# A change to a kernel

A Trainium2 kernel in raw Bass. Each change is traced through the code before it is run; then its result is given, and at the end why.

## The inputs

From the reference program:

~~~python
D_MODEL = 1024
BATCH = 1
SEQ = 256
DEPTH = 2
N_A_LAYERS = max(1, DEPTH // 2)
N_B_LAYERS = DEPTH - N_A_LAYERS
D_RNN = 1536
N_RNN_BLOCKS = 16
RNN_BLOCK = D_RNN // N_RNN_BLOCKS
CONV_WIDTH = 4
RGLRU_C = 8.0
D_FF = -(-8 * D_MODEL // (3 * 256)) * 256
N_HEADS = 16
N_KV_GROUPS = 4
HEADS_PER_GROUP = N_HEADS // N_KV_GROUPS
D_QK = 96
D_V = 64
ROPE_DIMS = D_QK // 4
ROPE_THETA = 500000.0
CMP_BLOCK = 32
CMP_STRIDE = 16
CMP_HIDDEN = 256
SEL_BLOCK = 64
SEL_TOPK = 8
WINDOW = 512
Q_BLOCK = 128
N_BRANCH = 3
EPS = 1e-6
DEPTH_2 = 1
CHUNK = 64
N_PREV_CHUNKS = 8
BAND = (N_PREV_CHUNKS + 1) * CHUNK
HEAD_DIM = 64
H_A = 8
H_B = 4
V_DIM_B = 2 * HEAD_DIM
W_A = H_A * HEAD_DIM
QK_B = H_B * 2 * HEAD_DIM
W_B = H_B * V_DIM_B
REL_CLIP = 128
N_REL = 2 * REL_CLIP + 1
ROT_DIM = HEAD_DIM // 4
D_FF_2 = 4 * D_MODEL
LN_EPS = 1e-5
RMS_EPS = 1e-5
NEG_INF = -1e30
DEEPNORM_ALPHA = (2.0 * DEPTH_2) ** 0.25
DEEPNORM_BETA = (8.0 * DEPTH_2) ** -0.25
N_GATES = 2
def setup_inputs(seed=0):
    out = dict(first_inputs(seed))
    for name, value in second_inputs(seed + 1).items():
        if name != "x":
            out[name + "_2"] = value
    return out
def setup_inputs(seed=0):
    import zlib
    import numpy as np
    out = dict(_drawn_inputs(seed))
    spreads = {}
    factors = {'norm_g': 3.971,
     'a_conv_b': 3.758,
     'a_b_ra': 8.0,
     'a_b_ix': 8.0,
     'kv_norm_g': 8.0,
     'cmp_pos_k': 8.0,
     'cmp_pos_v': 12.178,
     'b_gate_bias': 52.41,
     'b_gate_2': 6.33,
     'rel_bias_2': 2.995,
     'lambda_q1_2': 8.0,
     'lambda_k1_2': 8.0,
     'lambda_q2_2': 46.568,
     'lambda_k2_2': 36.936,
     'subln_g_2': 5.672,
     'ln1_b_2': 2.708,
     'ln2_b_2': 2.798}
    for name, (base, spread) in spreads.items():
        noise = np.random.default_rng([zlib.crc32(name.encode()), seed]).standard_normal(out[name].shape)
        drawn = base * np.exp(spread * noise) if base else spread * noise
        out[name] = __import__('jax').numpy.asarray(drawn.astype(out[name].dtype))
    for name, factor in factors.items():
        out[name] = (out[name] * factor).astype(out[name].dtype)
    return out
~~~

## The kernel

This version passes the check below. Parts that the changes do not touch are left out, as marked.

~~~python
from contextlib import ExitStack
import numpy as np
import concourse.bass as bass
from concourse import mybir
from concourse.alu_op_type import AluOpType as ALU
ACT = mybir.ActivationFunctionType
AX_X = mybir.AxisListType.X
F32 = mybir.dt.float32
F32R = mybir.dt.float32r
BF16 = mybir.dt.bfloat16
I32 = mybir.dt.int32
P = 128
S = 256
# ... lines 14 to 64 left out
SIGNALS = (
    "rounded", "low_done", "unit_used", "gates_zeroed",
    "half_set", "consts_cast", "added", "squared", "stat_done", "rstd_done", "zn_act", "zn_dve",
# ... lines 68 to 83 left out
def build(nc, a, out):
    with ExitStack() as top:
# ... lines 86 to 89 left out
        sig = {name: semaphore(name) for name in SIGNALS}
# ... lines 91 to 109 left out
        work = sb("work", [P, 4, 512], F32)
# ... lines 111 to 113 left out
        causal_b = sb("causal_b", [P, P], BF16)
        chunk_b = sb("chunk_b", [P, P], BF16)
        ident_b = sb("ident_b", [P, P], BF16)
# ... lines 117 to 122 left out
        banks = [top.enter_context(nc.psum_tensor(f"bank{i}", [P, 512], F32)) for i in range(8)]
# ... lines 124 to 280 left out
        BANK_ORDER = (4, 5, 6, 7, 0, 1, 2, 3)
# ... lines 282 to 288 left out
        def rnn_bank(x_):
            return BANK_ORDER[(x_ + 1) % 8]
# ... lines 291 to 300 left out
        for i in range(NS1 + 4):
            r = REST_AT.get(i, 0)
# ... lines 303 to 306 left out
            if i >= 4 and steps[i - 4][2] == 3:
                t, g, _ = steps[i - 4]
# ... lines 309 to 314 left out
        for i in range(-1, NS1):
# ... lines 316 to 318 left out
            r = REST_AT.get(i, -1)
# ... lines 320 to 325 left out
        b7_before = {use: b7_uses[x_ - 1][1] for x_, (use, _) in enumerate(b7_uses) if x_}
# ... lines 327 to 348 left out
            zeroed = 0
            for u, (kind, src) in enumerate(units):
                slot = u % N_RAW
                if u >= N_RAW:
                    sp.wait_ge(sig["low_done"], u - N_RAW + 1)
                if kind == "gates":
                    zeroed += 1
                    sp.wait_ge(sig["gates_zeroed"], zeroed)
                    for dst, piece in gate_pieces(src, raw[slot]):
                        sp.dma_start(dst, piece).then_inc(raw_landed[slot], 16)
                else:
                    p_, k_, n_ = src.shape
                    dst = raw[slot][0:p_, 0:k_ * n_].rearrange("p (k n) -> p k n", n=n_)
                    sp.dma_start(dst, src).then_inc(raw_landed[slot], 16)
            for t in range(NT):
                for n in range(2):
                    sp.wait_ge(sig["out_ready"], 2 * t + n + 1)
                    sp.dma_start(out[0, P * t:P * (t + 1), 512 * n:512 * n + 512],
                                 xres[:, t, 512 * n:512 * n + 512]).then_inc(s_out, 16)
            sp.wait_ge(s_out, 16 * 2 * NT)
        def gpsimd_program(pool):
            pool.memset(half[:, :], -0.5).then_inc(sig["half_set"], 1)
            def root(i):
                for t in range(NT):
                    if i == 0 and t == 0:
                        pool.wait_ge(sig["half_set"], 1)
                    pool.wait_ge(sig["stat_done"], 2 * i + t + 1)
                    pool.tensor_tensor(rstd[:, t:t + 1], stat[:, 4 + t:5 + t], half[:, 0:1],
                                       ALU.pow).then_inc(sig["rstd_done"], 1)
            root(0)
            pool.memset(xb[:, :, 0:CONV - 1], 0.0).then_inc(sig["zero_pad"], 1)
            for u, (kind, src) in enumerate(units):
                if kind == "gates":
                    pool.wait_ge(sig["low_done"], u - N_RAW + 1)
                    pool.memset(raw[u % N_RAW][:, :], 0.0).then_inc(sig["gates_zeroed"], 1)
            root(1)
            pool.wait_ge(sig["added"], 4)
            pool.dma_start(gb[:, :], a["gate_bias"]).then_inc(s_gb1, 16)
            pool.dma_start(w2k[:, :, :], a["cmp_w2_k"].rearrange("(m p) n -> p m n", p=P)).then_inc(s_w2, 16)
            pool.dma_start(w2v[:, :, :], a["cmp_w2_v"].rearrange("(m p) n -> p m n", p=P)).then_inc(s_w2, 16)
            pool.dma_start(pos_k[:, :], a["pos_k"]).then_inc(s_w2, 16)
            pool.dma_start(pos_v[:, :], a["pos_v"]).then_inc(s_w2, 16)
            root(2)
            pool.wait_ge(sig["keys_act"], 2)
            pool.wait_ge(sig["keys_dve"], 2)
            pool.memset(kv[:, :, 0:2 * 4 * DV], 0.0).then_inc(sig["vc_zero"], 1)
            pc = work_f[:, 1024:2048].rearrange("p (t h c) -> p t h c", t=NT, h=H1)
            pool.wait_ge(sig["bv_split"], 2)
            pool.memset(pc[:, :, :, NC:32], 0.0).then_inc(sig["pc_zero"], 1)
            root(3)
            pool.wait_ge(sig["added"], 12)
            pool.dma_start(bc[:, 0, :], a["final_g"][None, :].to_broadcast([P, D])).then_inc(s_fg, 16)
            pool.dma_start(pos_i[:, :], a["positions"]).then_inc(s_b2, 16)
            for i, nm in enumerate(("lambda_q1_2", "lambda_k1_2", "lambda_q2_2", "lambda_k2_2")):
                pool.dma_start(lamv[:, i, :], a[nm][0:1, :].to_broadcast([P, HD])).then_inc(s_b2, 16)
            pool.dma_start(subg[:, :], a["subln_g_2"][0:1, :].to_broadcast([P, 2 * HD])).then_inc(s_b2, 16)
            pool.dma_start(bias_e[:, :, :], a["rel_rows"]).then_inc(s_b2, 16)
            root(4)
            for t in range(NT):
                pool.wait_ge(sig["ob_var"], t + 1)
                pool.tensor_tensor(sbv[:, t, 1, :], sbv[:, t, 0, :], half[:, 0:HB], ALU.pow).then_inc(sig["ob_rstd"], 1)
            pool.wait_ge(sig["x2_ready"], 1)
            for i, nm in enumerate(("ln1_g_2", "ln1_b_2")):
                pool.dma_start(bc[:, i, :], a[nm][0:1, :].to_broadcast([P, D])).then_inc(s_ln1, 16)
            root(5)
            pool.wait_ge(sig["x3_done"], 2)
            for i, nm in enumerate(("ln2_g_2", "ln2_b_2")):
                pool.dma_start(bc[:, i, :], a[nm][0:1, :].to_broadcast([P, D])).then_inc(s_ln2, 16)
            root(6)
        def tensor_program(pe):
            def mm(out_, lhs, rhs, start, stop):
                return pe.matmul(out_, lhs, rhs, start=start, stop=stop, skip_group_check=True)
            def tr(out_, x, n=P):
                return pe.transpose(out_, x, ident[0:n, 0:n])
            def take(key):
                u = U[key]
                pe.wait_ge(sig["low_done"], u + 1)
                return whi[u % N_SPLIT], wlo[u % N_SPLIT]
            def three(out_, stat_, mov, cols_s, cols_m, start, stop):
                (sh, sl), (mh_, ml_) = stat_, mov
# ... lines 429 to 434 stand in the diff
                    for k in range(nk):
                        last = k == nk - 1
                        if xt is not None:
                            pe.wait_ge(sig["xt_lo"], xt + k + 1)
                        m = three(banks[bank][:, off:off + S], wv, (srch, srcl),
                                  lambda w: w[:, k, P * j:P * (j + 1)], lambda x: x[:, k, :], k == 0, last)
                    xt = None
                return m
            def accumulate(i, hi, lo, lh, ll, c0, first, last):
                wh, wl = (x[:, :].rearrange("p (k n) -> p k n", n=D) for x in (hi, lo))
                for t in range(NT):
                    for ns in (((0,), (1,)) if last else ((0, 1),)):
                        for j in range(2):
                            st, en = first and j == 0, last and j == 1
                            xh, xl = (x[:, c0 + j, P * t:P * (t + 1)] for x in (lh, ll))
                            for n in ns:
                                mm(banks[2 * t + n][:, :], xh, wh[:, j, 512 * n:512 * n + 512], st, False)
                            for n in ns:
                                mm(banks[2 * t + n][:, :], xh, wl[:, j, 512 * n:512 * n + 512], False, False)
                            for n in ns:
                                m = mm(banks[2 * t + n][:, :], xl, wh[:, j, 512 * n:512 * n + 512], False, en)
                        if last and (t, ns) != (1, (1,)):
                            m.then_inc(sig["acc_done"], 1)
# ... lines 458 to 463 stand in the diff
                    if i == 0 and t == 0:
                        pe.wait_ge(s_cst, 16)
                    if i == 7:
                        pe.wait_ge(sig["x3_done"], t + 1)
                    for k in range(KD):
                        if acc is not None and t == 0 and k >= 6:
                            pe.wait_ge(sig["added"], 4 * acc + 2 + k - 6 + 1)
                        m = tr(banks[BANK_ORDER[k]][:, P * t:P * (t + 1)], src[:, t, P * k:P * (k + 1)])
                        if t == NT - 1:
                            m.then_inc(sig["turned"], 1)
            def ffn(f, n, gated, xt):
                nb = n // FB
                g0 = (0, 11, 22)[f]
                for b in range(nb + 1):
                    s = b % 2
                    if b < nb:
                        bg, bu = 4 + 2 * s, 5 + 2 * s
                        hi, lo = take(("gate", f, b))
                        if b >= 2:
                            pe.wait_ge(sig["act_gate"], g0 + b - 1)
                        project_T(hi, lo, bg, xth, xtl, xt=xt if b == 0 else None).then_inc(sig["unit_used"], 1)
                        if gated:
                            hi, lo = take(("up", f, b))
                            if b >= 2:
                                pe.wait_ge(sig["h_made"], g0 + b - 1)
                            project_T(hi, lo, bu, xth, xtl).then_inc(sig["unit_used"], 1)
                    if b:
                        hi, lo = take(("down", f, b - 1))
                        pe.wait_ge(sig["h_split"], g0 + b)
                        accumulate((1, 3, 5)[f], hi, lo, hth[(b - 1) % 2], htl[(b - 1) % 2], 0, b == 1, b == nb)
            to_T(0, zn)
            for x_, (kind, n, j) in enumerate(rnn_uses):
                bank = rnn_bank(x_)
                if kind == "g":
                    if j == 0:
                        hi, lo = take((kind, n))
                        pe.wait_ge(sig["xc_ready"], (3 * n + 2) // 2 + 1)
                    if x_ >= 8:
                        pe.wait_ge(*rnn_freed(x_ - 8))
                    for mtx in range(2):
                        ins = [i for i in range(3) if (i, j) in tiles]
                        for i in ins:
                            col = 896 * mtx + P * tiles[(i, j)]
                            m = three(banks[bank][:, S * mtx:S * (mtx + 1)], (hi, lo), (ch, cl),
                                      lambda w: w[:, col:col + P], lambda x: x[:, 3 * n + i, :],
                                      i == ins[0], i == ins[-1])
                    m.then_inc(sig["unit_used"] if j == 2 else sig["gates_done"], 1)
                    continue
                hi, lo = take((kind, n))
                if x_ == 0:
                    pe.wait_ge(sig["xt_lo"], 2)
                elif x_ >= 8:
                    pe.wait_ge(*rnn_freed(x_ - 8))
                project_T(hi, lo, bank, xth, xtl, xt=0 if x_ == 0 else None).then_inc(sig["unit_used"], 1)
            for u6 in range(6):
                hi, lo = take(("rnn_out", u6))
                if u6 == 0:
                    for b in range(4):
                        pe.wait_ge(*rnn_last[b])
                pe.wait_ge(sig["p_ready"], u6 + 1)
                accumulate(0, hi, lo, ch, cl, 2 * u6, u6 == 0, u6 == 5)
            for b in range(4, 8):
                pe.wait_ge(*rnn_last[b])
            to_T(1, zn, acc=0)
            ffn(0, FF1, True, KD)
            to_T(2, zn, acc=1)
            def project_pieces(s_, key, xh, xl, w, banks_, waits):
                for hf in range(2):
                    hi, lo = take((*key, hf))
                    wh, wl = (x[:, 0:4 * w].rearrange("p (k n) -> p k n", n=w) for x in (hi, lo))
                    for t, bk in enumerate(banks_):
                        o = banks[bk][:, 0:w]
                        if hf == 0:
                            pe.wait_ge(*waits[t])
                        for k in range(4):
                            kk = 4 * hf + k
                            if s_ == 0 and t == 0:
                                pe.wait_ge(sig["xt_lo"], 2 * KD + kk + 1)
                            lhs = [x[:, kk, P * t:P * (t + 1)] for x in (xh, xl)]
                            mm(o, lhs[0], wh[:, k, :], kk == 0, False)
                            mm(o, lhs[0], wl[:, k, :], False, False)
                            m = mm(o, lhs[1], wh[:, k, :], False, kk == KD - 1)
# ... lines 546 to 554 left out
            def kv_slab(s_):
                for _ in project_pieces(s_, ("kv", s_), xth, xtl, min(512, KV - 512 * s_),
                                        (4 + 2 * (s_ % 2), 5 + 2 * (s_ % 2)), slab_waits(s_)):
                    pass
            def keys_T(off, n_out, waits, bks, twice=False):
                for g, bk in zip((0, 2), bks):
# ... lines 561 to 563 left out
                    for j in range(2):
                        for t in range(NT):
# ... lines 566 to 568 left out
                            if twice:
                                m = mm(at(dh), src, ident, True, True)
# ... lines 571 to 583 left out
            def hidden(n):
# ... lines 585 to 594 left out
                for j in range(8):
# ... lines 596 to 601 left out
                    mm(o, bh, wh[0:r_, j, :], st, False)
                    mm(o, bh, wl[0:r_, j, :], False, False)
                    m = mm(o, bl, wh[0:r_, j, :], False, en)
# ... lines 605 to 619 left out
            def heads_T(t, g, bank, signal):
                for j in range(4):
                    h = 4 * g + j
                    m = tr(banks[bank][0:DQK, P * j:P * (j + 1)], q[:, t, DQK * h:DQK * (h + 1)])
# ... lines 624 to 631 left out
            def scores_c(g, slots):
                for t, slot in enumerate(slots):
# ... lines 634 to 636 left out
                    for j in range(4):
                        col = (t * H1 + 4 * g + j) * NC
                        m = mm(banks[sc_bank][:, col:col + NC], qT[slot][:, j, :], kcT[:, NC * g:NC * (g + 1)], True,
# ... lines 640 to 656 left out
            for h_ in range(2):
                m = mm(banks[1][0:DQK, 0:G1 * NC], w2k[:, h_, :], hidT[:, 0, h_, :], h_ == 0, h_ == 1)
# ... lines 659 to 675 left out
            for p4 in range(4):
                ps_ = slice(32 * p4, 32 * p4 + NC)
                for g in range(G1):
                    for h_ in range(2):
                        m = mm(banks[2][ps_, DV * g:DV * (g + 1)], hidT[:, 1, h_, NC * g:NC * (g + 1)], w2v[:, h_, :],
# ... lines 681 to 683 left out
            def rest(r):
# ... lines 685 to 704 left out
                elif r >= 13:
# ... lines 706 to 709 left out
                    for g in (g0, g0 + 1):
                        m = mm(banks[7][:, 256 * (g - g0):256 * (g - g0 + 1)], pcT[:, t, g, :],
                               vcs[g // 2][:, g % 2, :, :].rearrange("p j v -> p (j v)"), True, True)
                    m.then_inc(sig["valued_c"], 1)
            def load_group(k):
                t, g, _ = steps[4 * k]
# ... lines 716 to 721 left out
            def scores(i):
# ... lines 723 to 731 left out
                if i == 0:
                    pe.wait_ge(sig["keys_act"], 4)
                    pe.wait_ge(sig["keys_dve"], 4)
                    pe.wait_ge(sig["consts_cast"], 1)
                o = banks[bk][:, 0:2 * nk].rearrange("p (b s) -> p b s", b=2)
                mm(o, qT[slot][:, j, :], kT[:, g, :, 0:nk], True, False)
                mm(o[:, :, nk - P:nk], ident_b[:, :], causal_b[:, None, :].to_broadcast([P, 2, P]), False,
# ... lines 739 to 752 left out
            def values1(i):
# ... lines 754 to 764 left out
                for b_, off in enumerate((off_vs, off_vw)):
                    o = banks[bk][:, DV * (2 * j + b_):DV * (2 * j + b_ + 1)]
                    for x_ in range(t + 1):
                        m = mm(o, pT[i % NB1][:, P * ((t + 1) * b_ + x_):P * ((t + 1) * b_ + x_ + 1)],
# ... lines 769 to 782 left out
            for t in range(NT):
                pe.wait_ge(sig["o_added"], max(o_at[(t, g)] for g in range(G1)))
                for k in range(KD):
                    if t == 0 and BANK_ORDER[k] in (0, 1):
                        pe.wait_ge(sig["o_added"], len(o_adds))
                    m = tr(banks[BANK_ORDER[k]][:, P * t:P * (t + 1)], o1[:, t, P * k:P * (k + 1)])
# ... lines 789 to 806 left out
            for _ in slab2(7):
# ... lines 808 to 819 left out
            def slabs_b():
                yield from slab2(8)
                for n_, _ in enumerate(slab2(9)):
# ... lines 823 to 825 left out
                for n_, _ in enumerate(slab2(10)):
# ... lines 827 to 829 left out
            def gates_b(c):
                u8, j = c // 2, c % 2
                hi, lo = take(("gates2", u8))
                bank = gate2_bank(c)
# ... lines 834 to 841 left out
                m = project_T(hi, lo, bank, xth, xtl, chunks=(j,), offs=(0,))
                m.then_inc(sig["unit_used"] if j else sig["gate2_done"], 1)
            def scores2(i):
                kind, h, t = steps2[i]
                nk = P * (t + 1)
                if kind == "a":
# ... lines 848 to 854 left out
                    mm(banks[bk][:, 0:nk], qaT[r0:r0 + HD, h // 2, P * t:P * (t + 1)],
# ... lines 856 to 859 left out
                for s2 in range(2):
                    r0 = HD * s2
                    o = banks[s2_banks(i)[s2]][:, 0:nk]
                    mm(o, qbT[r0:r0 + HD, h, P * t:P * (t + 1)], kbT[r0:r0 + HD, h, 0:nk], True, False)
                for s2 in range(2):
                    m = mm(banks[s2_banks(i)[s2]][:, nk - P:nk], ident_b[:, :], chunk_b[:, :], False, True)
# ... lines 866 to 879 left out
            def values2(i):
# ... lines 881 to 891 left out
                for x_ in range(t + 1):
                    m = mm(banks[bk][:, w * h:w * (h + 1)], pT2[i % NB2][:, P * x_:P * (x_ + 1)],
# ... lines 894 to 911 left out
            for t in range(NT):
                for k in range(KD):
                    if t == 0 and k == 0:
                        pe.wait_ge(sig["ob_ready"], 4)
                    if t == 0 and BANK_ORDER[k] in (7, 0, 1):
                        pe.wait_ge(sig["gate2_sig"], {7: 16, 0: 14, 1: 15}[BANK_ORDER[k]])
                    m = tr(banks[BANK_ORDER[k]][:, P * t:P * (t + 1)], ob[:, t, P * k:P * (k + 1)])
                    if t == NT - 1:
                        m.then_inc(sig["turned"], 1)
            for c0 in range(2):
                for x_ in range(2):
                    hi, lo = take(("branch", c0, x_))
                    ks_ = slice(4 * x_, 4 * x_ + 4)
                    for j in range(4):
                        bank = 4 * c0 + j
# ... lines 927 to 931 left out
                        m = project_T(hi, lo, bank, xth[:, ks_, :], xtl[:, ks_, :], 4, 512, (j,), (S * x_,),
# ... lines 933 to 944 left out
        def scalar_program(act):
# ... lines 946 to 974 left out
            def evac_T(i, *dsts):
                for k in range(KD):
                    act.wait_ge(sig["turned"], KD * i + k + 1)
                    for n_, (hi, gain) in enumerate(dsts):
                        ps = banks[BANK_ORDER[k]][:, 0:S]
# ... lines 980 to 1020 left out
            def input_pair(n):
                take_and_finish(("x", n))
                bank = rnn_bank(rnn_place[("x", n, 0)])
                pair = slice(2 * n, 2 * n + 2)
                act.wait_ge(sig["unit_used"], U[("x", n)] + 1)
                act.copy(xb[:, pair, CONV - 1:CONV - 1 + S],
                         banks[bank][:, :].rearrange("p (c s) -> p c s", c=2)).then_inc(sig["xb_made"], 1)
# ... lines 1028 to 1034 left out
            def y_pair(n):
                take_and_finish(("y", n))
                bank = rnn_bank(rnn_place[("y", n, 0)])
                act.wait_ge(sig["unit_used"], U[("y", n)] + 1)
                act.wait_ge(sig["xc_ready"], n + 1)
                fn(yy[:, 2 * n:2 * n + 2, :], banks[bank][:, :].rearrange("p (c s) -> p c s", c=2),
                   ACT.Gelu_apprx_tanh).then_inc(sig["gelu"], 1)
            def gate_group(g):
                take_and_finish(("g", g))
                for j in range(3):
                    c = 3 * g + j
                    bank = rnn_bank(rnn_place[("g", g, j)])
# ... lines 1047 to 1050 left out
                    fn(rr[:, c, :], banks[bank][:, 0:S], ACT.Sigmoid, bias=v_("bra", c)).then_inc(sig["sig_r"], 1)
                    fn(ii[:, c, :], banks[bank][:, S:2 * S], ACT.Sigmoid, bias=v_("bix", c)).then_inc(sig["sig_i"], 1)
# ... lines 1053 to 1158 left out
            def load_c(g, bank, slot):
# ... lines 1160 to 1162 left out
                act.copy(qT[slot][:, :, :],
                         banks[bank][0:DQK, :].rearrange("p (h s) -> p h s", h=4)).then_inc(sig["headsc_act"], 1)
# ... lines 1165 to 1271 left out
            for _ in slab2(7, va, 1.0):
# ... lines 1273 to 1330 left out
            for k in range(KD):
                act.wait_ge(sig["turned"], 6 * KD + k + 1)
                ps = banks[BANK_ORDER[k]][:, 0:S]
# ... lines 1334 to 1347 left out
        def vector_program(dve):
# ... lines 1349 to 1384 left out
            def evac_T(i, *dsts):
                for k in range(KD):
                    dve.wait_ge(sig["xt_hi"], KD * i + k + 1)
                    for hi, lo, gain, signal in dsts:
                        ps, h = banks[BANK_ORDER[k]][:, 0:S], hi[:, k, :].bitcast(F32)
# ... lines 1390 to 1420 left out
            dve.tensor_copy(causal_b[:, :], c_("causal", P))
            dve.tensor_copy(chunk_b[:, :], c_("chunk", P))
            dve.tensor_copy(ident_b[:, :], c_("ident", P)).then_inc(sig["consts_cast"], 1)
# ... lines 1424 to 1539 left out
            def rope(x, n_heads, rot, tc, ts_):
                h2 = rot // 2
                bc_ = lambda tab, lo_, hi_: tab[:, :, None, lo_:hi_].to_broadcast([P, NT, n_heads, hi_ - lo_])
# ... lines 1543 to 1571 left out
            for hf in range(2):
                ls = slice(CS * hf, CS * hf + CS)
                for g in range(G1):
                    m = tt(sum_k[:, g, :, ls], kl[:, g, hf:hf + NC, :],
                           pos_k[:, None, ls].to_broadcast([DQK, NC, CS]), ALU.add)
# ... lines 1577 to 1587 left out
            for odd in range(2):
                ps_ = slice(DV * odd, DV * odd + DV)
                for hf in range(2):
                    ks_ = slice(CS // 2 * hf, CS // 2 * hf + CS // 2)
                    for g in range(G1):
                        m = tt(sum_v[ps_, g, :, ks_], vl[ps_, g, hf:hf + NC, :, odd],
                               pos_v[ps_, None, ks_].to_broadcast([DV, NC, CS // 2]), ALU.add)
# ... lines 1595 to 1620 left out
            def load_c(g, bank, slot):
# ... lines 1622 to 1624 left out
                dve.tensor_copy(qT[slot][:, :, :],
                                banks[bank][0:DQK, :].rearrange("p (h s) -> p h s",
# ... lines 1627 to 1664 left out
            mk = lambda name: c_(name, NT * NC).rearrange("p (t c) -> p t c", t=NT)[:, :, None, :].to_broadcast(
                [P, NT, H1, NC])
            nmax, den, wgt = scl[:, 0], scl[:, 1], scl[:, 2]
            wide = lambda x: x[:, :, :, None].to_broadcast([P, NT, H1, NC])
# ... lines 1669 to 1746 left out
            def values1(i):
# ... lines 1748 to 1759 left out
                k = own.step(tt(src, src, rd1[:, t, hs, :, None].to_broadcast([P, 4, 2, DV]), ALU.mult))
# ... lines 1761 to 1780 left out
            def small():
                dve.wait_ge(s_b2, 16 * 7)
                tt(bias_e[:, :, P:S], bias_e[:, :, P:S], c_("chunk", P)[:, None, :].to_broadcast([P, HA, P]),
# ... lines 1784 to 1853 left out
            for _ in slab2(7, va, 1.0):
# ... lines 1855 to 1868 left out
            def slabs_b():
                yield from slab2(8, qb, RS)
                rotated(8, qb)
                for n_, _ in enumerate(slab2(9, kb, 1.0)):
# ... lines 1873 to 1876 left out
                for n_, _ in enumerate(slab2(10, vb, 1.0)):
# ... lines 1878 to 1906 left out
            def values2(i):
                kind, h, t = steps2[i]
                if kind == "a" and h == HA - 1:
# ... lines 1910 to 1914 left out
                    tt(ob[:, t, 0:WA].rearrange("p (h v) -> p h v", h=HA),
                       banks[bk][:, :].rearrange("p (h v) -> p h v", h=HA),
                       rd2[:, t, 0:HA, None].to_broadcast([P, HA, HD]), ALU.mult).then_inc(sig["ob_ready"], 1)
                if kind == "b" and h == HB - 1:
# ... lines 1919 to 1925 left out
                    k = own.step(tt(o, banks[2 + t][:, :].rearrange("p (h v) -> p h v", h=HB),
                                    sbv[:, t, 1, :, None].to_broadcast([P, HB, 2 * HD]), ALU.mult))
                    dve.wait_ge(own.sem, k)
                    tt(o, o, subg[:, None, :].to_broadcast([P, HB, 2 * HD]), ALU.mult).then_inc(sig["ob_ready"], 1)
# ... lines 1930 to 1943 left out
            for k in range(KD):
                dve.wait_ge(sig["xt_hi"], 6 * KD + k + 1)
                ps = banks[BANK_ORDER[k]][:, 0:S]
# ... lines 1947 to 1951 left out
            for c0 in range(2):
                for x_ in range(2):
                    split_ahead(("branch", c0, x_))
                for j in range(4):
                    c, bank = 4 * c0 + j, 4 * c0 + j
# ... lines 1957 to 1965 left out
                    tt(fa, gT[:, c, :], banks[bank][:, 0:S], ALU.mult)
                    k = own.step(tt(fb, gT[:, KD + c, :], banks[bank][:, S:2 * S], ALU.mult))
# ... lines 1968 to 2058 left out
~~~

## The check

Each version is built for the chip and then run in the instruction-level simulator with its race detector on. The run must end, and the outputs must be finite and agree with the reference within bounds. A version can fail by a data race, a semaphore race, a deadlock, NaN or inf, wrong values, a read of memory that it has not written, or a refusal by the build. The simulator fills memory that was never written with NaN and refuses most reads of bytes that still belong to an earlier tile. The race detector takes semaphore waits and drains, with what follows from them, as order. Queue order serves between TensorE's matmuls and transposes, except in the row-tile case below; on another engine it does not order a compute instruction's write after an earlier compute instruction's read, whatever the distance. It also counts as data races, when nothing orders them, two engines on one PSUM bank and 32-partition quadrant, reads included; two matmuls from different row tiles of one tiling mode into one bank and quadrant; and two Pool instructions in which different Q7 cores both read or both write the same 16 partitions, the cores being counted from each operand's start partition. A wait on an engine's compute instruction covers its earlier compute instructions. Most reads of SBUF or PSUM bytes last written under another tensor's name are refused, padding included.

## Change 1, to the kernel above

~~~diff
--- before.py
+++ after.py
@@ -429,6 +429,10 @@
                 mm(out_, cols_s(sh), cols_m(mh_), start, False)
                 mm(out_, cols_s(sh), cols_m(ml_), False, False)
                 return mm(out_, cols_s(sl), cols_m(mh_), False, stop)
+            def keep_busy(n, bank):
+                for _ in range(n):
+                    mm(banks[bank][:, S:2 * S].rearrange("p (a s) -> p a s", a=2), ident_b[:, :],
+                       causal_b[:, None, :].to_broadcast([P, 2, P]), True, True)
             def project_T(hi, lo, bank, srch, srcl, nk=KD, wcols=256, chunks=(0, 1), offs=(0, S), xt=None):
                 wv = [x[:, 0:nk * wcols].rearrange("p (k n) -> p k n", n=wcols) for x in (hi, lo)]
                 for j, off in zip(chunks, offs):
@@ -458,6 +462,10 @@
                 m.then_inc(sig["unit_used"], 1)
             def to_T(i, src, acc=None):
                 for t in range(NT):
+                    if i == 1 and t == 0:
+                        pe.wait_ge(sig["consts_cast"], 1)
+                    if i in (1, 2, 4, 5, 7):
+                        keep_busy({7: (24, 38)}.get(i, (6, 20))[t], 4)
                     if i in NORM_OF:
                         pe.wait_ge(sig["zn_dve"], 2 * NORM_OF[i] + t + 1)
                         pe.wait_ge(sig["zn_act"], 2 * NORM_OF[i] + t + 1)
~~~

### Trace

1. The diff, in order.
 - Hunk 1 defines `keep_busy(n, bank)`: n bf16 matmuls, stationary `ident_b`, moving `causal_b` broadcast to [P, 2, P], output columns 256:512 of the bank, start and stop both True, no increment.
 - Hunk 2, in `to_T`: at i=1, t=0 a wait on `consts_cast` >= 1; for i in 1, 2, 4, 5, 7 a call on bank 4, with 6 then 20 matmuls (24 then 38 at i=7), ahead of the `zn` waits.

2. Legality. K is 128, the stationary operand has 128 columns, and the moving operand has 2*128 = 256. The output is `rearrange("p (a s) -> p a s", a=2)` on [128, 256] fp32, 1 KiB inside one 2 KiB bank. `scores` already pairs `ident_b[:, :]` with the same broadcast of `causal_b`. All operands start at partition 0 and span every row, so no second row tile arises.

3. Who writes the operands? DVE casts `causal_b`, `chunk_b`, then `ident_b ... .then_inc(sig["consts_cast"], 1)`. A wait on that last instruction covers the earlier casts. The first `keep_busy` is at i=1, behind the new wait. Later calls follow on the same queue.

4. Can the new wait hang? The casts sit at the top level of `vector_program`, right after the helpers and well before `rope`. Lines 1390 to 1420 are left out. Nothing printed puts a wait for `turned` > 8 or for acc 0 ahead of them. No cycle is shown.

5. Can the fillers damage the transposes? Bank 4 is `BANK_ORDER[0]`. At t=0, k=0 the transpose fills columns 0:128. At t=1, 20 fillers write 256:512, then the transpose fills 128:256. The Trainium skill's PSUM page says `first_mm` clears the bank's bits and not its data; nothing accumulates onto columns 0:128 afterwards, so they stand.

6. Can the readers of this turn overlap the fillers? ACT waits `turned` >= 8*i + 1, raised only by the t=1, k=0 transpose, which follows all fillers in the queue; the TensorE page has matmuls complete in program order. At i=1 the threshold is 9, met after 6 + 20 fillers. DVE follows through `xt_hi`. No overlap here.

7. The fillers run before the `zn` waits, so are earlier readers of bank 4 finished at i=1? `for b in range(4, 8): pe.wait_ge(*rnn_last[b])` stands just before `to_T(1, zn, acc=0)`. Bank 4 is released there. Pending residual adds read banks 0 to 3, which the fillers do not touch.

8. i=2. D_FF = 2816 and `FB` is 256 by the g0 step of 11, so nb = 11. Gate blocks use bank 4 for b = 0, 2, ..., 10: the last block is in bank 4. In trip b=11 PE waits `h_split` >= 11 before the last `accumulate`. The split of block 10 needs its h, hence the read of gate bank 4. A middle trip, b=4, has `act_gate` >= 3, the count after block 2. i=5 repeats this with g0 = 11 and `h_split` >= 22, if the left-out call has the same form.

9. i=4. The previous use of bank 4 is the `o1` transpose, k=0. The output projection must consume all eight split chunks, each split by DVE after reading its bank, before its final matmuls; the exact waits are in left-out lines 789 to 806. `accumulate` itself writes only banks 0 to 3.

10. i=7. `4 * c0 + j` puts branch c=4 in bank 4, read by DVE in `fa` and `fb`. acc 4 is the remaining index beside 0, 1, 2, 3, 5, and its contraction over all chunks would need c=4's product first. Its code is in left-out lines 933 to 944. The 24 fillers precede `x3_done`, so this dependence and not that wait has to serve.

11. Later users of columns 256:512. `project_T` begins each chunk with start at k == 0, so the leftovers are overwritten. `evac_T` reads `0:S` only. Mask values, even large negative ones, therefore reach no output. No semaphore total changes, as the fillers increment nothing.

12. Weighing. No fault certain on every schedule appears. The riskiest access is the filler write to bank 4 ahead of the norm waits; at i=1 `rnn_last[4]` closes it, at i=2 `h_split`, and at 4 and 7 the data dependence of the preceding accumulation. The residual risk lies in left-out waits. The forecast is a pass.

Verdict before the run: it passes the check (chance of passing: 88 in 100).

### Result

The version passed the check. It also gave the right result on a Trainium2 chip.

## Why change 1 passed

A near version produced NaN or inf:

~~~text
NonfiniteError: work has 16579 nonfinite elements, 25.29754638671875%
~~~

From that version to this one:

~~~diff
--- before.py
+++ after.py
@@ -432,6 +432,6 @@
             def keep_busy(n, bank):
                 for _ in range(n):
-                    mm(banks[bank][:, :].rearrange("p (a s) -> p a s", a=4), ident_b[:, :],
-                       causal_b[:, None, :].to_broadcast([P, 4, P]), True, True)
+                    mm(banks[bank][:, S:2 * S].rearrange("p (a s) -> p a s", a=2), ident_b[:, :],
+                       causal_b[:, None, :].to_broadcast([P, 2, P]), True, True)
             def project_T(hi, lo, bank, srch, srcl, nk=KD, wcols=256, chunks=(0, 1), offs=(0, S), xt=None):
                 wv = [x[:, 0:nk * wcols].rearrange("p (k n) -> p k n", n=wcols) for x in (hi, lo)]
@@ -466,5 +466,5 @@
                         pe.wait_ge(sig["consts_cast"], 1)
                     if i in (1, 2, 4, 5, 7):
-                        keep_busy({7: (11, 18)}.get(i, (3, 9))[t], BANK_ORDER[0] if t == 0 else BANK_ORDER[3])
+                        keep_busy({7: (24, 38)}.get(i, (6, 20))[t], 4)
                     if i in NORM_OF:
                         pe.wait_ge(sig["zn_dve"], 2 * NORM_OF[i] + t + 1)
~~~

`to_T` puts both token tiles of chunk k in one bank: `banks[BANK_ORDER[k]][:, P * t:P * (t + 1)]`. At t=1 the fillers run between the t=0 transposes and their evacuation, so they must avoid columns 0:128. Here they write `S:2 * S`, columns 256:512 of bank 4, while the evacuation reads only `0:S`. Later projections into that half start with `k == 0`. Start clears written-bits over the bank but not data (PSUM page), and no transpose result is accumulated onto.

The near version wrote all 512 columns, at t=1 in `BANK_ORDER[3]`, bank 7. The t=0 transpose of k=3 already lay in columns 0:128 there and was replaced by identity times `causal_b`. The t=1 transpose then restored only columns 128:256. Evacuation thus took mask values as activations for the first tile. The message names nonfinite elements in `work` and no writer; that very large negative mask values drove later arithmetic to inf or NaN is likely.

The deciding rule comes from the code: a filler's output must miss every column written and not yet read. Reuse against earlier readers is closed at i=1 by `pe.wait_ge(*rnn_last[b])` and at i=2 by `h_split`.

The trace in hindsight. The forecast was right. Steps 5 and 11 decided it: the fillers stay in columns 256:512, the t=0 transpose in 0:128 stands, and evacuation reads `0:S`. Recounted: D_FF is 2816; 11 blocks put the last gate block, 10, in bank 4; the first k=0 evacuation at i=1 needs `turned` 9, after 26 fillers. Step 4 rested on left-out lines 1390 to 1420, step 9 on 789 to 806, and step 10 on 933 to 944 and a guess about the acc index. The pass settles these doubts for the simulator, and the chip run gave the right result.

To carry over. When dummy matmuls are inserted between writes that share a PSUM bank, compare their output columns with every column already written but not yet evacuated, separately for each trip of the loop.
